# A change to a kernel

A Trainium2 kernel in Tile. Each change is traced through the code before it is run; then its result is given, and at the end why.

## The inputs

From the reference program:

~~~python
D_MODEL = 1024
BATCH = 1
SEQ = 1024
DEPTH = 1
CHUNK = 64
N_META = 16
Q_BLOCK = 128
N_PAD = Q_BLOCK - N_META
PREFIX = N_PAD + N_META
MIX_WIDTH = D_MODEL
RET_HEADS = 4
RET_DV = (MIX_WIDTH // 2) // RET_HEADS
RET_DK = RET_DV // 2
FOX_HEADS = 8
FOX_DH = (MIX_WIDTH // 2) // FOX_HEADS
D_FF = 2816
CONV_W = 3
ROPE_BASE = 10000.0
EPS = 1e-6
NEG = -1e30
RET_QK = RET_HEADS * RET_DK
RET_V = RET_HEADS * RET_DV
FOX_W = FOX_HEADS * FOX_DH
SPLIT_POINTS = (RET_QK, 2 * RET_QK, 2 * RET_QK + RET_V, 2 * RET_QK + 2 * RET_V,
                2 * RET_QK + 2 * RET_V + FOX_W, 2 * RET_QK + 2 * RET_V + 2 * FOX_W,
                2 * RET_QK + 2 * RET_V + 3 * FOX_W)
IN_WIDTH = 2 * RET_QK + 2 * RET_V + 3 * FOX_W + FOX_HEADS
kernel_name = "hymba_retention_fox_convffn_block"
_drawn_inputs = setup_inputs
def setup_inputs(seed: int = 0) -> dict:
    key = jax.random.key(seed)
    ks = jax.random.split(key, 13)
    f32 = jnp.float32
    return {
        "x": jax.random.normal(ks[0], (BATCH, SEQ, D_MODEL), f32),
        "meta_tokens": jax.random.normal(ks[1], (N_META, D_MODEL), f32),
        "attn_norm_g": 1.0 + 0.02 * jax.random.normal(ks[2], (DEPTH, D_MODEL), f32),
        "w_in": jax.random.normal(ks[3], (DEPTH, D_MODEL, IN_WIDTH), f32) * D_MODEL ** -0.5,
        "fox_forget_b": jax.random.uniform(ks[4], (DEPTH, FOX_HEADS), f32, 1.0, 5.0),
        "ret_norm_g": 1.0 + 0.02 * jax.random.normal(ks[5], (DEPTH, RET_V), f32),
        "w_out": jax.random.normal(ks[6], (DEPTH, MIX_WIDTH, D_MODEL), f32) * MIX_WIDTH ** -0.5,
        "ffn_norm_g": 1.0 + 0.02 * jax.random.normal(ks[7], (DEPTH, D_MODEL), f32),
        "w_up": jax.random.normal(ks[8], (DEPTH, D_MODEL, 2 * D_FF), f32) * D_MODEL ** -0.5,
        "conv_w": jax.random.normal(ks[9], (DEPTH, CONV_W, D_FF), f32) * CONV_W ** -0.5,
        "conv_b": 0.02 * jax.random.normal(ks[10], (DEPTH, D_FF), f32),
        "w_down": jax.random.normal(ks[11], (DEPTH, D_FF, D_MODEL), f32) * D_FF ** -0.5,
        "final_norm_g": 1.0 + 0.02 * jax.random.normal(ks[12], (D_MODEL,), f32),
    }
def setup_inputs(seed=0):
    import zlib
    import numpy as np
    out = dict(_drawn_inputs(seed))
    spreads = {}
    factors = {'attn_norm_g': 2.919,
     'ret_norm_g': 6.514,
     'ffn_norm_g': 4.136,
     'conv_b': 6.086,
     'final_norm_g': 2.891}
    for name, (base, spread) in spreads.items():
        noise = np.random.default_rng([zlib.crc32(name.encode()), seed]).standard_normal(out[name].shape)
        drawn = base * np.exp(spread * noise) if base else spread * noise
        out[name] = __import__('jax').numpy.asarray(drawn.astype(out[name].dtype))
    for name, factor in factors.items():
        out[name] = (out[name] * factor).astype(out[name].dtype)
    return out
~~~

## The kernel

This version passes the check below. Parts that the changes do not touch are left out, as marked.

~~~python
from contextlib import ExitStack, nullcontext
import numpy as np
import concourse.bass as bass
import concourse.tile as tile
from concourse import mybir
from concourse.bass import bass_isa
from concourse._compat import with_exitstack
F32 = mybir.dt.float32
F32R = mybir.dt.float32r
AF = mybir.ActivationFunctionType
ALU = mybir.AluOpType
PSUM = bass.MemoryType.PSUM
DRAM = bass.MemoryType.DRAM
P = 128
NM = 16
NF = 1024
NT = NM + NF
Q0 = 14
NQ = NT - Q0
KT = 8
NH_R = 4
NH_F = 8
NFT = 22
EPS = 1e-6
NEG = -1e30
CH_Q = [(0, 342), (342, 342), (684, 342)]
CX_T = [(0, 272), (272, 256), (528, 256), (784, 256)]
CX_Q = [(0, 258), (258, 256), (514, 256), (770, 256)]
TT = [(0, NM)] + [(NM + P * j, P) for j in range(8)]
KTILES = [(P * j, min(P, NT - P * j)) for j in range(9)]
S_AG, S_FG, S_LG, S_RG = 0, 8, 16, 24
S_CW, S_CB, S_FB, S_END = 28, 94, 116, 124
FX = {}
# ... lines 34 to 43 left out
CW = 272
XG = [0, NM + 256, NM+512, NM+768, NT]
# ... lines 46 to 50 left out
RV = 3
# ... lines 52 to 54 left out
NA = 6
NB_ = 0
RB = 2
# ... lines 58 to 68 left out
FCH = [(0, 512), (512, 256), (768, 256)]
SUME = [255, 0, 0]
OUTE = [127, 8, 66]
@with_exitstack
def tile_hymba_block(ctx, tc, xt, xn, wrv0, wrv1, wft, wout, wup, wdn, small, cst, rope, dtab, out):
    nc = tc.nc
    act, dve, pool, pe, sp = nc.scalar, nc.vector, nc.gpsimd, nc.tensor, nc.sync
    def f(t):
        return t.bitcast(F32)
    def mk(es, name, bufs=1, **kw):
        return es.enter_context(tc.tile_pool(name=name, bufs=bufs, reuse_waits="tile", **kw))
    cp = mk(ctx, "const")
    dr = ctx.enter_context(tc.tile_pool(name="dram", bufs=1, space=DRAM))
    eps_ = ExitStack()
    pj = mk(eps_, "psj", 3, space=PSUM)
    pq = mk(eps_, "psq", 3, space=PSUM)
    pv = mk(eps_, "psv", 2, space=PSUM)
    names = {id(pj): "psj", id(pq): "psq", id(pv): "psv"}
    mix_d = [dr.tile([P, NQ], F32, name=f"mix{k}") for k in range(KT)]
    def bank(pl):
        n = names[id(pl)]
        return pl.tile([P, 512], F32, tag=n, name=n)
    sm = cp.tile([P, S_END], F32, name="sm")
    idf = cp.tile([P, P], F32, name="idf")
    idr = cp.tile([P, P], F32R, name="idr")
    ones = cp.tile([P, 1], F32, name="ones")
    epsc = cp.tile([P, 1], F32, name="epsc")
# ... lines 96 to 100 left out
    def split(hi, lo, src, eng_lo):
        act.copy(hi, src)
        eng_lo.tensor_tensor(lo, src, f(hi), op=ALU.subtract)
    def rstd(d, n, src, scale, pl):
        pc, fc = (104, 10) if n == NT else (114, 9)
        ps = bank(pl)
        for c in range(fc):
            pe.matmul(ps[:pc, c:c + 1], lhsT=src[:, c::fc], rhs=ones, start=True, stop=True)
        r = cp.tile([P, 10], F32, tag="rst", name="rst", bufs=2)
        act.activation(r[:pc, :fc], ps[:pc, :fc], AF.Sqrt, bias=epsc[:pc], scale=scale)
        dve.reciprocal(r[:pc, :fc], r[:pc, :fc])
        sp.dma_start(d.rearrange("o (p c) -> (o p) c", c=fc), r[:pc, :fc])
    sp_ = mk(ctx, "st", 2)
    wa = ExitStack()
    xp = mk(wa, "xp")
    def xbuf(ci, name):
        return xp.tile([P, KT * 272 if ci == 0 else 2 * NQ], F32R, tag="x0" if ci == 0 else "xc", name=name,
                       bufs=2 if ci == 0 else 6)
    xc = [[xbuf(ci, f"x{e}{ci}")[:, :KT * (b - a)].rearrange("p (k n) -> p k n", k=KT) for e in "hl"]
          for ci, (a, b) in enumerate(zip(XG, XG[1:]))]
    def X(e, k, a, n):
        ci = max(i for i in range(4) if XG[i] <= a)
        return xc[ci][e][:, k, a - XG[ci]:a - XG[ci] + n]
    wb = ExitStack()
# ... lines 125 to 128 left out
    def stage(nm, dt=F32):
        return sp_.tile([P, NT], dt, tag="st", name=nm)
    def load_ft(name, eng_lo, after=None):
        off = FX[name]
        hs, ls = [], []
        for half in range(2):
            raw = wf.tile([P, 512], F32, tag="raw", name="f_raw", bufs=RB)
            with tc.issue_after(after.ins) if after is not None else nullcontext():
                sp.dma_start(raw, wft[:, off + half * 512:off + (half + 1) * 512])
            h = wg.tile([P, 4, P], F32R, tag="fh", name="f_hi")
# ... lines 139 to 144 left out
        hs, ls = unit
        pss = []
# ... lines 147 to 155 left out
        w_h, w_l = wt[k]
# ... lines 157 to 162 left out
        raw = pool_.tile([P, 520], F32, tag="raw", name="rv_raw", bufs=RV)
# ... lines 164 to 171 left out
        t1, t2, t3, t4 = [bb.tile([P, n], F32, tag=f"fg{i}", name=f"fg{i}") for i in range(4)]
        dve.scalar_tensor_tensor(t1, zf, -1.0, zf, op0=ALU.mult, op1=ALU.max)
        act.activation(t1, t1, AF.Exp, scale=-1.0)
        dve.tensor_scalar(t2, t1, 1.0, None, op0=ALU.add)
# ... lines 176 to 178 left out
        dve.tensor_tensor(t2, t2, t4, op=ALU.add)
# ... lines 180 to 182 left out
        dve.tensor_tensor(t1, t1, t2, op=ALU.mult)
        dve.tensor_scalar(t2, zf, 0.0, None, op0=ALU.min)
        dve.tensor_tensor(t2, t2, t1, op=ALU.subtract)
        tri = bb.tile([P, 2 * P], F32, tag="tri", name="tri")
        sp.dma_start(tri, cst[:, P:3 * P])
        ps = bank(pq)
# ... lines 189 to 219 left out
    def retention(p, wt, ps_first):
# ... lines 221 to 233 left out
        for b in range(4):
# ... lines 235 to 309 left out
            for s in range(2):
# ... lines 311 to 346 left out
                if b < 3:
# ... lines 348 to 353 left out
                    R = rss[s]
# ... lines 355 to 404 left out
    for _ in range(WARM):
        pe.matmul(bank(pv), lhsT=zt[:, 0:P], rhs=zt[:, P:], start=True, stop=True)
# ... lines 407 to 414 left out
        c0, c1 = XG[gi], XG[gi + 1]
# ... lines 416 to 424 left out
        tiles = TT[XT[gi]:XT[gi + 1]]
        n = len(tiles)
        r_ = rts[gi][:, XT[gi]:XT[gi] + n]
        for i, (t0, r) in enumerate(tiles):
# ... lines 429 to 431 left out
        act.activation(r_, r_, AF.Sqrt, bias=epsc, scale=1.0 / 1024)
# ... lines 433 to 457 left out
        ps = bank(pv)
# ... lines 459 to 468 left out
        for ps, (a, n) in proj_t(load_ft(f"rg{h}", (dve, pool)[GL[h]], lx[-1] if h == 0 else None), CX_Q, Q0):
# ... lines 470 to 478 left out
        raw, rc = stage("sraw")[:, :NQ], stage("src")[:, :NQ]
        sp.dma_start(raw, mix_d[k])
        sp.dma_start(rc, ro_d[k].to_broadcast([P, NQ]))
        pool.tensor_tensor(raw, raw, rc, op=ALU.mult)
        sp.dma_start(mixg_d[k], raw)
    EARLY = 6
    units_w = ["fq0", "fk0", "fv0", "fq1", "fk1", "fv1", "rg2", "fq2", "fk2", "fv2", "rg3", "fq3", "fk3", "fv3"] + [f"wo{d}" for d in range(KT)]
    raws, wts, qst, kst = {}, {}, {}, {}
    def w_dma(u):
        if u < len(units_w):
            nm = units_w[u]
            src = wout[int(nm[2])] if nm[:2] == "wo" else wft[:, FX[nm]:FX[nm] + KT * P]
            raws[u] = []
            for hf in range(2):
                n = (NA - 4) * P if nm[:2] == "wo" and int(nm[2]) < EARLY and hf else 512
                raw = wf.tile([P, 512], F32, tag="raw", name="f_raw", bufs=RB)
# ... lines 495 to 510 left out
    pO, pj = (mk(ef, n, 2, space=PSUM) for n in ("psO", "psD"))
# ... lines 512 to 518 left out
    HS = (slice(0, 64), slice(64, P))
# ... lines 520 to 543 left out
                h = wg.tile([P, 4, P], F32R, tag="fh", name="f_hi")
# ... lines 545 to 547 left out
    def v_tiles(vst, p, g0, g1):
        T = bank(pT)
# ... lines 550 to 552 left out
        for a, b, r in ((g0, min(g1, 8), P), (8, g1, NT - 8 * P)):
            if a < b:
                src = T[:r, (a - g0) * P:(b - g0) * P].rearrange("p (j s e) -> p j s e", s=2, e=64)
                hi, lo = vaH[p % 2][:r, a:b, 0::2, :], vaL[p % 2][:r, a:b, 0::2, :]
# ... lines 557 to 570 left out
    mt = {}
    def dense():
        late, c = [], 0
        def add(*x):
# ... lines 575 to 584 left out
        for u, nm in enumerate(units_w):
# ... lines 586 to 589 left out
            chunks = CX_Q if kind in ("fq", "rg") else CX_T
            t0 = Q0 if kind in ("fq", "rg") else 0
# ... lines 592 to 597 left out
            for ci, (a, n) in enumerate(chunks):
                ps = bank(pj)
                for k in range(KT):
                    w_h, w_l = (t[:, k % 4, :] for t in wts[u][k // 4])
# ... lines 602 to 624 left out
        for _, g in late:
# ... lines 626 to 630 left out
    def prep_k(h):
        p, s = divmod(h, 2)
        h_, o_ = HS[s], HS[1 - s]
# ... lines 634 to 643 left out
    def prep_q(h):
        p, s = divmod(h, 2)
        h_, o_ = HS[s], HS[1 - s]
# ... lines 647 to 651 left out
    def max_step(h, j):
        s = h % 2
        t0, R = KTILES[j]
        q_ = Q0 if j == 0 else 0
        w = min(NT, P * j + P)
        for ci, a in enumerate(range(0, w, 512)):
            n = min(512, w - a)
            last = a + n == w
# ... lines 660 to 672 left out
    def max_rows(h, m2):
        s = h % 2
        T = bank(pT)
# ... lines 676 to 682 left out
    def head_units(h):
        us = []
        for ci, (qs, qn) in enumerate(CHUNKS):
# ... lines 686 to 699 left out
    NU = len(units) // NH_F
    pt, po_ = {}, {}
    def part_s(t):
        h, ci, parts = units[t]
        s = h % 2
        ps = bank(pS)
        pf = fp.tile([P, 512], F32, tag="pf", name="pf", bufs=3)
        P2 = fp.tile([P, 2, 512], F32R, tag="P2", name="P2", bufs=4)
        spans = []
        for (i, q0, n, off) in parts:
            t0, r = KTILES[i]
# ... lines 711 to 726 left out
    def part_d(t):
        P2, pf, spans = pt[t]
# ... lines 729 to 731 left out
    def part_v(t):
        h, ci, parts = units[t]
# ... lines 734 to 737 left out
        if (h, ci) not in po_:
            po_[h, ci] = bank(pO)
        po = po_[h, ci]
        for x, (i, q0, n, off) in enumerate(parts):
# ... lines 742 to 750 left out
        h_, o_ = HS[s], HS[1 - s]
# ... lines 752 to 786 left out
    def load_m(k, m):
        raw = f(m)[:, 1, :]
# ... lines 789 to 793 left out
    hres = [dr.tile([P, NQ], F32, name=f"hres{d}") for d in range(EARLY)]
    hst = {}
    def h_load(d):
        if d < EARLY:
            hst[d] = stage("hst")[:, :NQ] if wA[0] is None else wA[0].tile([P, NQ], F32, tag="hst", name="hst", bufs=3)
            sp.dma_start(hst[d], xt[:, d * NT + Q0:(d + 1) * NT])
    def fill(u0):
        pss = {}
        def part(d, ci, ks, first, stop):
            if first:
                pss[ci] = bank(pj)
            ps, (a, n) = pss[ci], CH_Q[ci]
            for k in ks:
                w_h, w_l = (t[:, k % 4, :] for t in wts[u0 + d][k // 4])
                for i, (w_, hl) in enumerate(((w_h, 0), (w_h, 1), (w_l, 0))):
                    pe.matmul(ps[:, :n], lhsT=w_, rhs=mt[k][:, hl, a:a + n],
                              start=(first and k == ks[0] and i == 0), stop=(stop and k == ks[-1] and i == 2))
                    yield 160
            if stop:
                dve.tensor_tensor(hst[d][:, a:a + n], ps[:, :n], hst[d][:, a:a + n], op=ALU.add)
        h_load(0)
        w_dma(u0 + 1)
        for d in range(EARLY):
            h_load(d + 1)
            if d == 0:
                yield from part(d, 0, range(4), True, False)
                yield from part(d, 1, range(4), True, False)
                split_m(4)
                split_m(5)
                yield from part(d, 0, range(4, 6), False, True)
                yield from part(d, 1, range(4, 6), False, True)
            else:
                yield from part(d, 0, range(6), True, True)
                w_split(u0 + d + 1)
                w_dma(u0 + d + 2)
                yield from part(d, 1, range(6), True, True)
# ... lines 830 to 832 left out
            yield from part(d, 2, range(6), True, True)
            sp.dma_start(hres[d], hst[d])
        w_split(u0 + EARLY + 1)
    wA, wb_done = [None], [False]
    ENG = {mybir.EngineType.PE, mybir.EngineType.DVE, mybir.EngineType.Activation, mybir.EngineType.Pool}
    LAG = 3
    so = ExitStack()
    dn = dense()
    done = [0]
    def run(upto):
        while done[0] < upto:
            c = next(dn, 0)
# ... lines 845 to 847 left out
    U = KT * 9 * 160
    V = U
    F = EARLY * 9 * NA * 160
# ... lines 851 to 858 left out
    with tc.manual_schedule(engines=ENG):
        for s_ in range(2):
            rs_ = fp.tile([P, NQ], F32, tag="o", name="rss", bufs=2)
            head_sum(2 + s_, rs_, sqs[s_], slice(0, NQ))
# ... lines 863 to 879 left out
        for t in range(len(units) + LAG):
            h, at = divmod(t, NU)
            if h < 7:
                want = GOAL[h] + (GOAL[h + 1] - GOAL[h]) * (at + 1) // NU
# ... lines 884 to 886 left out
            if h == 6 and at == 4:
                fqs.close()
                wA[0] = mk(fqs, "wA", side="right")
            if h == 6 and at == 4:
                m7 += [mt[7][:, 0, :], mt[7][:, 1, :]]
            if h == 6 and at == 12:
                load_m(6, mt[6])
            if h == 7 and at == 4:
# ... lines 895 to 899 left out
            if 0 < h and at == 6:
                norm1(h - 1)
            if 0 < h and at == 10:
                norm2(h - 1)
            if t < len(units):
                if h < 7:
                    if at == 0 and h > 0:
                        prep_q(h + 1)
                    if at == 1 and h > 0:
                        prep_k(h + 1)
                    for j in range(9):
                        if SPLIT[j] == at:
                            max_step(h + 1, j)
                    if at == SPLIT[8]:
                        m2 = max_end(h + 1)
                    if at == SPLIT[8] + 1:
                        max_rows(h + 1, m2)
            run(want)
            if t - LAG >= 0:
                part_v(t - LAG)
        run(1 << 50)
# ... lines 921 to 939 stand in the diff
        wh = wo.tile([P, CK], F32R, tag="eh", name="wo_h", bufs=2)
# ... lines 941 to 948 stand in the diff
                w_h, w_l = (w_[:, (k - NA) * P:(k - NA + 1) * P] for w_ in w)
# ... lines 950 to 1092 stand in the diff
                pool.tensor_tensor(ot, ot, prs, op=ALU.mult)
# ... lines 1094 to 1128 stand in the diff
    t = np.arange(NT)
    ang = ((t + 112).astype(np.float32)[:, None] * inv[None, :]).astype(np.float32).astype(f64)
    cos, sin = np.cos(ang), np.sin(ang)
    blk0 = np.where(t < NM, NM, NM + 256 * ((t - NM) // 256))
    gam = 1.0 - 2.0 ** (-5.0 - np.arange(NH_R))
    rope = np.zeros((2, P, 9, 384), np.float32)
    for p in range(2):
        ws = [gam[2 * p + s] ** (t - blk0) for s in range(2)]
        ws += [gam[2 * p + s] ** (blk0 + 256 - t) * 0.125 for s in range(2)]
        cw = np.stack([w[:, None] * cos for w in ws], 1)
        sw = np.stack([np.stack([-w[:, None] * sin, w[:, None] * sin], 1) for w in ws], 1)
        row = np.concatenate([cw.reshape(NT, 128), sw.reshape(NT, 256)], 1)
        for j, (t0, r) in enumerate(TT):
            rope[p, :r, j] = row[t0:t0 + r]
    dtab = np.zeros((NH_R, P, 514), np.float32)
    n = np.arange(P)
    for h in range(NH_R):
# ... lines 1146 to 1148 left out
        same = (k // 64) == (q // 64)
        dtab[h, :, 0:128] = gi * np.where(q >= k, 1.0, np.where(same, g ** (2.0 * np.maximum(k - q, 0)), 0.0))
        dtab[h, :, 128:256] = gi
        k, q = np.arange(NM)[:, None], np.arange(Q0, Q0 + 258)[None, :]
# ... lines 1153 to 1157 left out
    return cst, rope.reshape(2, P, 9 * 384), dtab
def _pack(inputs):
    a = {k: np.asarray(v) for k, v in inputs.items()}
    tr = lambda w: w.reshape(-1, P, w.shape[1]).transpose(1, 0, 2)
    xt = tr(np.concatenate([a["meta_tokens"], a["x"][0]], 0).T)
    W = a["w_in"][0]
    c = lambda s, n: list(range(s, s + n))
    pk = lambda cols: tr(W[:, cols]).reshape(P, -1)
    rv = [pk(c(128 * p, 128) + c(256 + 128 * p, 128) + (c(3072, 8) if p == 0 else []) + c(512 + 256 * p, 256))
          for p in range(2)]
# ... lines 1168 to 1174 stand in the diff
                        + [v(a["conv_w"][0][i]) for i in range(3)]
                        + [v(a["conv_b"][0]), np.broadcast_to(a["fox_forget_b"][0], (P, 8))], 1)
    cst, rope, dtab = _tables()
    ar = {"xt": xt.reshape(P, -1), "xn": np.concatenate([a["meta_tokens"], a["x"][0]], 0), "wrv0": rv[0], "wrv1": rv[1], "wft": wft, "wout": wo, "wup": wu, "wdn": wd, "small": sm,
          "cst": cst, "rope": rope, "dtab": dtab}
    return {k: np.ascontiguousarray(x) for k, x in ar.items()}
def kernel(**inputs):
# ... lines 1182 to 1186 left out
    o = nc.dram_tensor("out_0_dram", (NF, NF), F32, kind="ExternalOutput").ap()
# ... lines 1188 to 1191 left out
    return np.ascontiguousarray(got.T).reshape(1, NF, NF)
~~~

## The check

Each version is built for the chip and then run in the instruction-level simulator with its race detector on. The run must end, and the outputs must be finite and agree with the reference within bounds. A version can fail by a data race, a semaphore race, a deadlock, NaN or inf, wrong values, a read of memory that it has not written, or a refusal by the build. The simulator fills memory that was never written with NaN and refuses most reads of bytes that still belong to an earlier tile. Tile gives a tile its slot at its first write; tiles of one tag take their slots in the order in which the code first writes them, while other ready work may be reordered; a deadlock over slots is found when the kernel is built.

## Change 1, to the kernel above

~~~diff
--- before.py
+++ after.py
@@ -921,19 +921,30 @@
     fqs.close()
     fa.close()
     ef.close()
-    pj = mk(ctx, "psj", 3, space=PSUM)
-    pq = mk(ctx, "psq", 3, space=PSUM)
-    pv = mk(ctx, "psv", 2, space=PSUM)
-    names.update({id(pj): "psj", id(pq): "psq", id(pv): "psv"})
-    hr_ = mk(ctx, "hr", side="right")
-    H = [hr_.tile([P, NQ], F32, name=f"H{d}") for d in range(KT)]
-    fh = ExitStack()
-    hp = mk(fh, "hp", side="right")
-    hss = [hp.tile([P, 2, NQ], F32R, name=f"hs{d}") for d in range(KT)]
-    wo = mk(fh, "wo", side="right")
-    acc2 = stage("acc2")[:, :NQ]
+    pa, pb, pc, px = (mk(ctx, n, 2, space=PSUM) for n in ("psa", "psb", "psc", "psx"))
+    names.update({id(pa): "psa", id(pb): "psb", id(pc): "psc", id(px): "psx"})
+    PAIR = ((0, 514, 258, 2), (514, 512, 256, 0))
     ORD = (6, 7, 0, 1, 2, 3, 4, 5)
+    SEQ = (("A11", "B11"), ("S2", "T2"), ("A12", "B21"), ("S3", "T3"), ("S1", "T1"), ("A22", "T4"), ("S4", "B22"))
     CK = (KT - NA) * P
+    KH = NFT // 2
+    bo, ho, hz = (ExitStack() for _ in range(3))
+    b0 = mk(bo, "b0", side="right")
+    h1 = mk(ho, "h1", side="right")
+    wo = mk(ho, "wo", side="right")
+    h0 = mk(hz, "h0", side="right")
+    Hp = [(h0, h1)[p].tile([P, KT, PAIR[p][1]], F32, name=f"Hp{p}") for p in range(2)]
+    hsave = [dr.tile([P, NQ], F32, name=f"hs{d}") for d in range(KT)]
+    ops = [{}, {}]
+    def b_tile(p, nm):
+        if p == 0:
+            ops[p][nm] = b0.tile([P, 2, 4, 258 if nm in ("B11", "B21") else 256], F32R, name=f"B0{nm}")
+        else:
+            n = 256
+            t = xp.tile([P, KT * 272], F32R, tag="x0", name=f"B1{nm}", bufs=2) if nm == "B11" else \
+                xp.tile([P, 2 * NQ], F32R, tag="xc", name=f"B1{nm}", bufs=6)
+            ops[p][nm] = t[:, :8 * n].rearrange("p (h k n) -> p h k n", h=2, k=4)
+        return ops[p][nm]
     def load_w(d):
         raw = wo.tile([P, CK], F32, tag="eraw", name="wo_raw", bufs=2)
         sp.dma_start(raw, wout[d][:, NA * P:])
@@ -941,8 +952,10 @@
         wl = wo.tile([P, CK], F32R, tag="el", name="wo_l", bufs=2)
         split(wh, wl, raw, pool)
         return wh, wl
-    def rest_mm(di, d, w):
-        pss = [bank(pj if di % 2 == 0 else pq) for _ in CH_Q]
+    def rest_mm(p, di, d, w):
+        c0, cw, _, _ = PAIR[p]
+        ch = [(0, 258), (258, 256)] if p == 0 else [(0, 512)]
+        pss = [bank((pa, pb)[di % 2]) for _ in ch]
         k0 = NA if d < EARLY else 0
         for k in range(k0, KT):
             if d < EARLY:
@@ -950,143 +963,457 @@
             else:
                 w_h, w_l = (w_[:, k % 4, :] for w_ in w[k // 4])
             for i, (w_, hl) in enumerate(((w_h, 0), (w_h, 1), (w_l, 0))):
-                for ps, (a, n) in zip(pss, CH_Q):
-                    pe.matmul(ps[:, :n], lhsT=w_, rhs=mt[k][:, hl, a:a + n],
+                for ps, (a, n) in zip(pss, ch):
+                    pe.matmul(ps[:, :n], lhsT=w_, rhs=mt[k][:, hl, c0 + a:c0 + a + n],
                               start=(k == k0 and i == 0), stop=(k == KT - 1 and i == 2))
-        return pss
-    def rest_h(d, pss):
-        for ps, (a, n) in zip(pss, CH_Q):
-            dve.tensor_tensor(H[d][:, a:a + n], ps[:, :n], H[d][:, a:a + n], op=ALU.add)
-        act.activation(hss[d][:, 0, :], H[d], AF.Copy, scale=sm[:, S_FG + d:S_FG + d + 1])
-    def rest_l(d):
-        dve.scalar_tensor_tensor(hss[d][:, 1, :], H[d], sm[:, S_FG + d:S_FG + d + 1], f(hss[d])[:, 0, :],
-                                 op0=ALU.mult, op1=ALU.subtract)
-    def rest_s(d):
+            if k == KT // 2:
+                yield None
+        yield pss, ch
+    accs = [None, None]
+    def rest_h(p, d, r):
+        c0, cw, _, _ = PAIR[p]
+        for ps, (a, n) in zip(*r):
+            hsl = Hp[p][:, d, a:a + n]
+            dve.tensor_tensor(hsl, ps[:, :n], hsl, op=ALU.add)
+        sp.dma_start(hsave[d][:, c0:c0 + cw], Hp[p][:, d, :])
         if d == ORD[0]:
-            act.activation(acc2, H[d], AF.Square)
+            accs[p] = stage("acc")[:, :cw] if p == 0 else wo.tile([P, 512], F32, name="acc1")
+            act.activation(accs[p], Hp[p][:, d, :], AF.Square)
         else:
-            sq = stage("sq3")[:, :NQ]
-            act.activation(sq, H[d], AF.Square)
-            (pool if d in (0, 2) else dve).tensor_tensor(acc2, acc2, sq, op=ALU.add)
-    def up_w(ft):
-        hs, ls = [], []
-        for half in range(2):
-            raw = wu.tile([P, 1024], F32, tag="raw", name="u_raw", bufs=2)
-            h = wu.tile([P, 4, 2, P], F32R, tag="uh", name="u_hi")
-            l = wu.tile([P, 4, 2, P], F32R, tag="ul", name="u_lo")
-            sp.dma_start(raw, wup[ft, :, half * 1024:(half + 1) * 1024])
-            split(h.rearrange("p a b c -> p (a b c)"), l.rearrange("p a b c -> p (a b c)"), raw, pool)
-            hs.append(h)
-            ls.append(l)
-            if ft == 0:
+            sq = stage("sq3")[:, :cw] if p == 0 else bank(pc)
+            act.activation(sq, Hp[p][:, d, :], AF.Square)
+            (dve, pool)[p == 0].tensor_tensor(accs[p], sq, accs[p], op=ALU.add)
+    on = wo.tile([P, P], F32, name="on")
+    def norm(p):
+        starts = [0, 128, 256, 384] + ([386] if p == 0 else [])
+        ps = bank(px)
+        m = len(starts)
+        for j, s_ in enumerate(starts):
+            pe.matmul(ps[:, j:j + 1], lhsT=accs[p][:, s_:s_ + P], rhs=ones, start=True, stop=True)
+        r = wo.tile([P, 5], F32, tag="fr", name="fr", bufs=2)[:, :m]
+        act.activation(r, ps[:, :m], AF.Sqrt, bias=epsc, scale=1.0 / 1024)
+        dve.reciprocal(r, r)
+        dgs = []
+        for j in range(m):
+            dgs.append(wo.tile([P, P], F32, tag="dg", name="dg", bufs=3))
+            dve.tensor_scalar(dgs[-1], idf, r[:, j:j + 1], None, op0=ALU.mult)
+            if j == 2:
                 yield
-        yield hs, ls
-    def up_mm(w, ab, pss, chunks, t0):
-        hs, ls = w
-        for ki, k in enumerate(ORD):
-            wh_, wl_ = hs[k // 4][:, k % 4, ab, :], ls[k // 4][:, k % 4, ab, :]
-            for i, (w_, hl) in enumerate(((wh_, 0), (wh_, 1), (wl_, 0))):
-                for ps, (a, n) in zip(pss, chunks):
-                    pe.matmul(ps[:, :n], lhsT=w_, rhs=hss[k][:, hl, t0 + a:t0 + a + n],
-                              start=(ki == 0 and i == 0), stop=(ki == KT - 1 and i == 2))
-    rb2d = dr.tile([1, NQ], F32, name="rb2_d")
-    ew = []
-    with tc.manual_schedule(engines=ENG):
-        for d in ORD:
-            sp.dma_start(H[d], hres[d] if d < EARLY else xt[:, d * NT + Q0:(d + 1) * NT])
-        for di, d in enumerate(ORD):
-            if di in (0, 1):
-                ew.append(load_w(di))
-                w = wts[units_w.index(f"wo{d}")]
-            else:
-                w = ew.pop(0)
-            pss = rest_mm(di, d, w)
-            if 1 < di and di < EARLY:
-                ew.append(load_w(di))
-            rest_h(d, pss)
-            if di:
-                rest_l(ORD[di - 1])
-                rest_s(ORD[di - 1])
-            if di == 1:
-                wb.close()
-                wu = mk(fh, "wu", 2, side="right")
-                w0 = up_w(0)
-            if di in (4, 5):
-                next(w0)
-        rest_l(ORD[-1])
-        pa0 = [bank(pj) for _ in CH_Q]
-        w0 = next(w0)
-        up_mm(w0, 0, pa0, CH_Q, 0)
-        rest_s(ORD[-1])
-        rstd(rb2d, NQ, acc2, 1.0 / 1024, pv)
-    wa.close()
-    fw = mk(ctx, "fw")
-    rb2 = fw.tile([P, NQ], F32, name="rb2")
-    sp.dma_start(rb2, rb2d.to_broadcast([P, NQ]))
-    def up(ft):
-        if ft == 0:
-            w, pa = w0, pa0
+        pr = bank(px)
+        for j in range(m):
+            o_ = pr[:, j * P:(j + 1) * P] if j < 4 else ps[:, P:2 * P]
+            pe.matmul(o_, lhsT=on, rhs=dgs[j], start=True, stop=True)
+        yield [(pr, 0, 512)] + ([(ps[:, 2 * P - 2:2 * P], 512, 2)] if p == 0 else [])
+    def build(p, prs):
+        c0, cw, n, off = PAIR[p]
+        H_ = Hp[p]
+        c2 = cw - 256
+        def hn(d):
+            for ps, a, w in prs:
+                h = H_[:, d, a:a + w]
+                dve.scalar_tensor_tensor(h, h, sm[:, S_FG + d:S_FG + d + 1], ps[:, :w], op0=ALU.mult, op1=ALU.mult)
+        def hi(t, src):
+            act.copy(t[:, 0], src)
+        def lo(t, src, eng):
+            eng.tensor_tensor(t[:, 1], src, f(t[:, 0]), op=ALU.subtract)
+        half = lambda i, c, w=256: H_[:, 4 * i:4 * i + 4, c:c + w]
+        B11, B12, B21, B22 = (half(i, c) for i in range(2) for c in (off, c2))
+        def raw(nm, i, c, w):
+            t = b_tile(p, nm)
+            src = half(i, c, w)
+            hi(t, src)
+            lo(t, src, pool)
+        def tsub(nm, x, y):
+            v = stage(nm)[:, :1024].rearrange("p (k n) -> p k n", k=4)
+            dve.tensor_tensor(v, x, y, op=ALU.subtract)
+            return v
+        def tput(nm, v):
+            t = b_tile(p, nm)
+            hi(t, v)
+            lo(t, v, dve)
+        for d in range(2):
+            hn(d)
+        yield
+        for d in range(2, 4):
+            hn(d)
+        raw("B11", 0, 0, n)
+        yield
+        T1 = tsub("T1", B12, B11)
+        hn(4)
+        yield
+        for d in range(5, 8):
+            hn(d)
+        yield
+        T2 = tsub("T2", B22, T1)
+        tput("T2", T2)
+        yield
+        raw("B21", 1, 0, n)
+        tput("T1", T1)
+        yield
+        T3 = tsub("T3", B22, B12)
+        tput("T3", T3)
+        yield
+        T4 = tsub("T4", B21, T2)
+        tput("T4", T4)
+        yield
+        raw("B22", 1, c2, 256)
+        yield
+    raws = {}
+    def raw_load(ft, pl):
+        raws[ft] = [pl.tile([P, 2, 512], F32, tag="uraw", name="u_raw", bufs=2) for _ in range(2)]
+        for hf in range(2):
+            sp.dma_start(raws[ft][hf].rearrange("p a b -> p (a b)"), wup[ft, :, hf * 1024:(hf + 1) * 1024])
+    srcs, units_u = {}, {}
+    def sums(ft, nm):
+        r0, r1 = raws[ft]
+        A = {"A11": r0[:, 0], "A21": r0[:, 1], "A12": r1[:, 0], "A22": r1[:, 1]}
+        s_ = srcs.setdefault(ft, dict(A))
+        t = Wr.tile([P, 512], F32, tag=nm, name=nm)
+        x, y, o = {"S1": ("A21", "A22", ALU.add), "S2": ("S1", "A11", ALU.subtract),
+                   "S3": ("A11", "A21", ALU.subtract), "S4": ("A12", "S2", ALU.subtract)}[nm]
+        pool.tensor_tensor(t, s_[x], s_[y], op=o)
+        s_[nm] = t
+    def split_u(t, src, eng):
+        act.copy(t[:, 0], src)
+        eng.tensor_tensor(t[:, 1], src, f(t[:, 0]), op=ALU.subtract)
+    def unit(ft, i):
+        nm = SEQ[i][0]
+        t = Wu.tile([P, 2, 512], F32R, tag="unit", name="unit", bufs=5)
+        split_u(t, srcs[ft][nm], dve)
+        units_u[ft, i] = t
+    BK = {}
+    def prod(ft, i, p):
+        nm = SEQ[i][1]
+        n = 258 if p == 0 and i in (0, 2) else 256
+        key = (ft, p, "ababcbc"[i])
+        new = i in (0, 1, 4)
+        if new:
+            BK[key] = bank({"a": pa, "b": pb, "c": pc}[key[2]])
+        ps = BK[key]
+        w, o = units_u[ft, i], ops[p][nm]
+        for k in range(4):
+            for j, (wi, hl) in enumerate(((0, 0), (0, 1), (1, 0))):
+                pe.matmul(ps[:, :n], lhsT=w[:, wi, k * P:(k + 1) * P], rhs=o[:, hl, k, :],
+                          start=(new and k == 0 and j == 0), stop=(k == 3 and j == 2), skip_group_check=not new)
+    s1t, ats, bts = {}, {}, {}
+    def post(ft, i, p):
+        c0, _, n, off = PAIR[p]
+        B_ = lambda x: BK[ft, p, x][:, off if x == "a" else 0:][:, :256]
+        fr = 512 * p
+        if i == 0:
+            s1t[p] = Wu.tile([P, 256], F32, tag=f"s1{p}", name="s1")
+            act.copy(s1t[p], B_("a"))
+        elif i == 1:
+            if p == 0:
+                ats[ft] = Wu.tile([P, NQ], F32, tag="at", name="at")
+            at = ats[ft]
+            dve.tensor_tensor(at[:, c0 + n:c0 + n + 256], B_("b"), s1t[p], op=ALU.add)
+        elif i == 2:
+            act.copy(ats[ft][:, c0:c0 + n], BK[ft, p, "a"][:, :n])
+        elif i == 3:
+            if p == 0:
+                bts[ft] = Wu.tile([P, NF], F32, tag="bt", name="bt")
+            dve.tensor_tensor(bts[ft][:, fr + 256:fr + 512], B_("b"), s1t[p], op=ALU.add)
+        elif i == 4:
+            x = bts[ft][:, fr + 256:fr + 512]
+            dve.tensor_tensor(x, B_("c"), x, op=ALU.add)
+        elif i == 5:
+            dve.tensor_tensor(bts[ft][:, fr:fr + 256], B_("b"), s1t[p], op=ALU.add)
         else:
-            w = next(up_w(ft))
-            pa = [bank(pj) for _ in CH_Q]
-            up_mm(w, 0, pa, CH_Q, 0)
-        at = fw.tile([P, NQ], F32, tag="at", name="at")
-        for ps, (a, n) in zip(pa, CH_Q):
-            dve.tensor_tensor(at[:, a:a + n], ps[:, :n], rb2[:, a:a + n], op=ALU.mult)
+            x = ats[ft][:, c0 + n:c0 + n + 256]
+            dve.tensor_tensor(x, B_("c"), x, op=ALU.add)
+    cas, us = {}, {}
+    def conv1(ft):
+        at = ats[ft]
         cw = [sm[:, S_CW + 22 * i + ft:S_CW + 22 * i + ft + 1] for i in range(3)]
-        ca = fw.tile([P, NF], F32, tag="ca", name="ca")
+        ca = cas[ft] = stage("ca")[:, :NF]
         act.activation(ca, at[:, 0:NF], AF.Copy, scale=cw[0])
         dve.scalar_tensor_tensor(ca, at[:, 1:1 + NF], cw[1], ca, op0=ALU.mult, op1=ALU.add)
         dve.scalar_tensor_tensor(ca, at[:, 2:2 + NF], cw[2], ca, op0=ALU.mult, op1=ALU.add)
+    u_d = {nm: dr.tile([KH, P, 512], F32, name=f"u{nm}") for nm in ("B11", "B12", "B21", "B22", "T1", "T2", "T3", "T4")}
+    s_d = {nm: dr.tile([KH, P, 512], F32, name=f"w{nm}") for nm in ("S1", "S2", "S3", "S4")}
+    old = {}
+    def t_load(kt):
+        old[kt] = po_s.tile([P, 2, 512], F32, tag="old", name="old")
+        sp.dma_start(old[kt][:, 0], u_d["T1"][kt])
+        sp.dma_start(old[kt][:, 1], u_d["B12"][kt])
+    def conv2(ft):
+        ca = cas.pop(ft)
         act.activation(ca, ca, AF.Silu, bias=sm[:, S_CB + ft:S_CB + ft + 1])
-        chb = [(0, 512), (512, 512)]
-        pb = [bank(pv) for _ in chb]
-        up_mm(w, 1, pb, chb, 2)
-        bt = fw.tile([P, NF], F32, tag="bt", name="bt")
-        for ps, (a, n) in zip(pb, chb):
-            dve.tensor_tensor(bt[:, a:a + n], ps[:, :n], rb2[:, 2 + a:2 + a + n], op=ALU.mult)
-        dve.tensor_tensor(bt, bt, ca, op=ALU.mult)
-        u = fw.tile([P, 2, NF], F32R, tag="u", name="u", bufs=2)
-        act.copy(u[:, 0, :], bt)
-        dve.tensor_tensor(u[:, 1, :], bt, f(u)[:, 0, :], op=ALU.subtract)
-        wraw = fw.tile([P, 1024], F32, tag="draw", name="d_raw")
-        sp.dma_start(wraw, wdn[ft])
-        wh = fw.tile([P, 1024], F32R, tag="dh", name="d_hi", bufs=2)
-        wl = fw.tile([P, 1024], F32R, tag="dl", name="d_lo", bufs=2)
-        split(wh, wl, wraw, pool)
-        return u, wh, wl
-    def down(sts, c0, n, d):
-        ps = bank(pq)
-        for i, (u, wh, wl) in enumerate(sts):
-            w_h, w_l = wh[:, d * P:(d + 1) * P], wl[:, d * P:(d + 1) * P]
-            pe.matmul(ps[:, :n], lhsT=w_h, rhs=u[:, 0, c0:c0 + n], start=(i == 0), stop=False)
-            pe.matmul(ps[:, :n], lhsT=w_h, rhs=u[:, 1, c0:c0 + n], start=False, stop=False)
-            pe.matmul(ps[:, :n], lhsT=w_l, rhs=u[:, 0, c0:c0 + n], start=False, stop=(i == len(sts) - 1))
-        hsl = H[d][:, 2 + c0:2 + c0 + n]
-        dve.tensor_tensor(hsl, hsl, ps[:, :n], op=ALU.add)
-    prev = []
-    for ft in range(NFT):
-        prev.append(up(ft))
-        if 0 < ft < NFT - 1:
-            for d in range(KT):
-                for c0 in (0, 512):
-                    down(prev[:1], c0, 512, d)
-            prev.pop(0)
-    fh.close()
-    es = mk(ctx, "es", 2, side="right")
-    on = es.tile([P, P], F32, name="on", bufs=1)
-    pool.memset(on, 1.0)
-    outs = []
-    def emit(c0, n, ci, pr):
-        if OUTE[ci]:
-            prs = es.tile([P, 512], F32, tag="prs", name="prs")[:, :n]
-            act.copy(prs, pr)
-        m = 512 // n
-        for d in range(KT):
+        u = us[ft] = po_s.tile([P, 2, 512], F32, tag="u", name="u", bufs=2)
+        dve.tensor_tensor(u.rearrange("p a b -> p (a b)"), bts.pop(ft), ca, op=ALU.mult)
+        hi = ft // KH
+        kt = ft % KH
+        for t_ in range(2):
+            sp.dma_start(u_d[f"B{1 + hi}{1 + t_}"][kt], u[:, t_])
+    def tsum(ft):
+        u = us.pop(ft)
+        kt = ft % KH
+        def one(nm, x, y):
+            tg = "T2" if nm == "T1" else nm
+            t = po_s.tile([P, 512], F32, tag=f"{tg}o", name=f"{nm}o")
+            dve.tensor_tensor(t, x, y, op=ALU.subtract)
+            sp.dma_start(u_d[nm][kt], t)
+            return t
+        if ft < KH:
+            one("T1", u[:, 1], u[:, 0])
+        else:
+            o = old.pop(kt)
+            t2 = one("T2", u[:, 1], o[:, 0])
+            one("T3", u[:, 1], o[:, 1])
+            one("T4", u[:, 0], t2)
+    sdt = {}
+    def sd_load(ft):
+        kt, hf = divmod(ft, 2)
+        sdt[0] = sd_buf[:, 0:1024].rearrange("p (a b) -> p a b", a=4)
+        sdt[1] = sd_buf[:, 1024:2048].rearrange("p (a b) -> p a b", a=4)
+        for i in range(2):
+            for dh in range(2):
+                sp.dma_start(sdt[0][:, 2 * i + dh], wdn[kt + KH * i][:, 512 * dh + 256 * hf:512 * dh + 256 * hf + 256])
+    def sd_sum(ft):
+        kt, hf = divmod(ft, 2)
+        A11, A21, A12, A22 = (sdt[0][:, i] for i in range(4))
+        S1, S2, S3, S4 = (sdt[1][:, i] for i in range(4))
+        pool.tensor_tensor(S1, A21, A22, op=ALU.add)
+        pool.tensor_tensor(S2, S1, A11, op=ALU.subtract)
+        pool.tensor_tensor(S3, A11, A21, op=ALU.subtract)
+        pool.tensor_tensor(S4, A12, S2, op=ALU.subtract)
+        for nm, t in zip(("S1", "S2", "S3", "S4"), (S1, S2, S3, S4)):
+            sp.dma_start(s_d[nm][kt][:, 256 * hf:256 * hf + 256], t)
+    DSEQ = (("A11", "B11"), ("S2", "T2"), ("A12", "B21"), ("S3", "T3"), ("S1", "T1"), ("A22", "T4"), ("S4", "B22"))
+    d_raw, d_units, d_next = {}, {}, [0]
+    dp = [None, None]
+    def d_src(nm, kt):
+        if nm[0] == "A":
+            return wdn[kt + KH * (int(nm[2]) - 1)][:, 512 * (int(nm[1]) - 1):512 * int(nm[1])]
+        return (s_d if nm[0] == "S" else u_d)[nm][kt]
+    def d_load(g):
+        if g < 7 * KH and g not in d_raw:
+            i, kt = divmod(g, KH)
+            pl, tg, nb = (Wr, "uraw", 2) if g < 2 else (dp[0], "draw", 6)
+            d_raw[g] = pl.tile([P, 2, 512], F32, tag=tg, name="d_raw", bufs=nb)
+            for x in range(2):
+                sp.dma_start(d_raw[g][:, x], d_src(DSEQ[i][x], kt))
+    def d_unit():
+        g, x = divmod(d_next[0], 2)
+        if g >= 7 * KH:
+            return
+        d_next[0] += 1
+        if x == 0:
+            d_load(g)
+        i, kt = divmod(g, KH)
+        pl, nb = (Wu, 5) if g < 2 else (dp[1], 12)
+        t = pl.tile([P, 2, 512], F32R, tag="unit", name="d_u", bufs=nb)
+        split_u(t, d_raw[g][:, x], dve)
+        d_units[g, x] = t
+        if x == 1:
+            d_raw.pop(g)
+            if dp[0] is not None:
+                d_load(g + 5)
+    X = Y = None
+    def d_mm(g, j, c, n, new):
+        i, kt = divmod(g, KH)
+        a_, b_ = d_units[g, 0], d_units[g, 1]
+        ps = (X, Y)[i in (1, 3, 5)][j]
+        for m, (wi, hl) in enumerate(((0, 0), (0, 1), (1, 0))):
+            pe.matmul(ps[:, c:c + n], lhsT=a_[:, wi, j * P:(j + 1) * P], rhs=b_[:, hl, c:c + n],
+                      start=(new and m == 0), stop=(kt == KH - 1 and m == 2), skip_group_check=i in (2, 3, 5, 6))
+    wz = ExitStack()
+    LA = 3
+    with tc.manual_schedule(engines=ENG):
+        pool.memset(on, 1.0)
+        small = [d for d in ORD if d < EARLY] * 2
+        ew = [load_w(small.pop(0)) for _ in range(2)]
+        def h_loads(p):
+            c0, cw, _, _ = PAIR[p]
+            for d in ORD:
+                sp.dma_start(Hp[p][:, d, :], hres[d][:, c0:c0 + cw] if d < EARLY else
+                             xt[:, d * NT + Q0 + c0:d * NT + Q0 + c0 + cw])
+        def wo_w(d):
+            return ew.pop(0) if d < EARLY else wts[units_w.index(f"wo{d}")]
+        h_loads(0)
+        for di, d in enumerate(ORD):
+            *_, r = rest_mm(0, di, d, wo_w(d))
+            if d < EARLY:
+                ew.append(load_w(small.pop(0)))
+            rest_h(0, d, r)
+            if di == 1:
+                h_loads(1)
+        *_, r = rest_mm(1, 0, 6, wo_w(6))
+        nrm = norm(0)
+        next(nrm)
+        rest_h(1, 6, r)
+        mm = rest_mm(1, 1, 7, wo_w(7))
+        next(mm)
+        bld = build(0, next(nrm))
+        r = next(mm)
+        next(bld)
+        next(bld)
+        rest_h(1, 7, r)
+        wb.close()
+        Wr = mk(wz, "Wr")
+        raw_load(0, Wr)
+        for di, d in enumerate(ORD[2:], 2):
+            *_, r = rest_mm(1, di, d, wo_w(d))
+            if small:
+                ew.append(load_w(small.pop(0)))
+            next(bld, None)
+            if di == 4:
+                next(bld)
+            rest_h(1, d, r)
+            if di == 3:
+                sums(0, "S1")
+                sums(0, "S2")
+        for _ in bld:
+            pass
+        hz.close()
+        Wu = mk(wz, "Wu")
+        unit(0, 0)
+        prod(0, 0, 0)
+        nrm = norm(1)
+        next(nrm)
+        unit(0, 1)
+        sums(0, "S3")
+        sums(0, "S4")
+        prod(0, 1, 0)
+        bld = build(1, next(nrm))
+        sd_buf = xp.tile([P, KT * 272], F32, tag="x0", name="sd", bufs=2)
+        unit(0, 2)
+        post(0, 0, 0)
+        next(bld)
+        next(bld)
+        unit(0, 3)
+        lastp = [(1, 0)]
+        for x, (i, p) in enumerate([(2, 0), (3, 0), (4, 0), (0, 1), (1, 1), (5, 0), (2, 1), (6, 0),
+                                    (3, 1), (4, 1), (5, 1), (6, 1)]):
+            prod(0, i, p)
+            post(0, *lastp.pop())
+            next(bld, None)
+            if x == 0:
+                unit(0, 4)
+            if x == 3:
+                unit(0, 5)
+            if x == 4:
+                unit(0, 6)
+            if x == 7:
+                for _ in bld:
+                    pass
+                ho.close()
+                po_ = mk(bo, "po", side="right")
+                raw_load(1, po_)
+                sums(1, "S1")
+                sums(1, "S2")
+            if x >= 9:
+                unit(1, x - 9)
+            if x == 10:
+                sums(1, "S3")
+            lastp.append((i, p))
+        po_s = po_
+        sd_load(0)
+        for ft in range(1, NFT):
+            pl = (Wr, po_s)
+            for i in range(7):
+                for p in range(2):
+                    prod(ft, i, p)
+                pf, pi = (ft, i - 1) if i else (ft - 1, 6)
+                if (pf, pi) == (0, 6):
+                    post(0, *lastp.pop())
+                else:
+                    for p in range(2):
+                        post(pf, pi, p)
+                if i == 0:
+                    conv1(ft - 1)
+                    if ft + 1 < NFT:
+                        raw_load(ft + 1, pl[(ft + 1) % 2])
+                    if ft >= KH:
+                        t_load(ft - KH)
+                if i == 1:
+                    conv2(ft - 1)
+                    sums(ft, "S4")
+                if i == 2:
+                    tsum(ft - 1)
+                if i == 5:
+                    sd_sum(ft - 1)
+                    sd_load(ft)
+                g = 7 * ft + i + LA
+                if g < 7 * NFT:
+                    unit(*divmod(g, 7))
+                else:
+                    d_unit()
+                if ft + 1 < NFT:
+                    if i in (3, 4, 6):
+                        sums(ft + 1, {3: "S1", 4: "S2", 6: "S3"}[i])
+        post(NFT - 1, 6, 0)
+        post(NFT - 1, 6, 1)
+        conv1(NFT - 1)
+        conv2(NFT - 1)
+        tsum(NFT - 1)
+        sd_sum(NFT - 1)
+        bo.close()
+        do = ExitStack()
+        dp[0] = mk(do, "dr", side="right")
+        dp[1] = mk(do, "du", side="right")
+        for g in range(2, 6):
+            d_load(g)
+        H2 = [xp.tile([P, 2 * NQ], F32, tag="xc", name=f"H{i}", bufs=6)[:, :2 * NF].rearrange("p (a n) -> p a n", a=2)
+              for i in range(4)]
+        H = [H2[d % 4][:, d // 4] for d in range(KT)]
+        H0, H1 = slice(0, 512), slice(512, NF)
+        X = [bank(pl) for pl in (pa, pa, pc, pc)]
+        Y = [bank(pl) for pl in (pb, pb, px, px)]
+        s1d = {}
+        def d_post(i, j):
+            ps = (X, Y)[i in (1, 3, 5)][j]
+            if i == 0:
+                if j % 2 == 0:
+                    s1d[j] = Wu.tile([P, NF], F32, tag="bt", name="s1d") if j else Wu.tile([P, NQ], F32, tag="at", name="s1d")
+                    s1d[j], s1d[j + 1] = s1d[j][:, 0:512], s1d[j][:, 512:1024]
+                act.copy(s1d[j], ps)
+                for d, c in ((j, H1), (4 + j, H0), (4 + j, H1)):
+                    pool.tensor_tensor(H[d][:, c], H[d][:, c], s1d[j], op=ALU.add)
+                return
+            for d, c in {1: [(j, H1)], 2: [(j, H0)], 3: [(4 + j, H1)], 4: [(4 + j, H1)], 5: [(4 + j, H0)]}[i]:
+                dve.tensor_tensor(H[d][:, c], ps, H[d][:, c], op=ALU.add)
+        es = None
+        acs = {}
+        def sq_add(ci, d):
+            c0, n = FCH[ci]
+            hsl = H[d][:, c0:c0 + n]
+            if ci not in acs:
+                acs[ci] = es.tile([P, n], F32, name=f"ac{ci}")
+                act.activation(acs[ci], hsl, AF.Square)
+            else:
+                sq = es.tile([P, 512], F32, tag="sq4", name="sq4", bufs=4)[:, :n]
+                act.activation(sq, hsl, AF.Square)
+                (pool if ci == 0 else dve).tensor_tensor(acs[ci], acs[ci], sq, op=ALU.add)
+        prd = {}
+        def f_norm(ci):
+            c0, n = FCH[ci]
+            m = n // P
+            ps = (pb, px)[ci % 2].tile([P, 512], F32, tag=("psb", "psx")[ci % 2], name="nps")
+            for j in range(m):
+                pe.matmul(ps[:, j:j + 1], lhsT=acs[ci][:, j * P:(j + 1) * P], rhs=ones, start=True, stop=True)
+            r = es.tile([P, 4], F32, tag="fr", name="fr", bufs=3)[:, :m]
+            act.activation(r, ps[:, :m], AF.Sqrt, bias=epsc, scale=1.0 / 1024)
+            dve.reciprocal(r, r)
+            pr = (pb, px)[ci % 2].tile([P, 512], F32, tag=("psb", "psx")[ci % 2], name="pr")[:, :n]
+            for j in range(m):
+                dg = es.tile([P, P], F32, tag="dg", name="dg", bufs=4)
+                dve.tensor_scalar(dg, idf, r[:, j:j + 1], None, op0=ALU.mult)
+                pe.matmul(pr[:, j * P:(j + 1) * P], lhsT=on, rhs=dg, start=True, stop=True)
+            prd[ci] = [pr, None]
+            if OUTE[ci]:
+                prd[ci][1] = es.tile([P, n], F32, name=f"prs{ci}")
+                act.copy(prd[ci][1], pr)
+        fo = {}
+        def f_emit(ci, d):
+            c0, n = FCH[ci]
+            pr, prs = prd[ci]
+            m = 512 // n
             if d % m == 0:
-                o2 = es.tile([P, m, n], F32, tag=f"fo{n}", name="fo", bufs=8)
-            ot = o2[:, d % m, :]
-            hsl = H[d][:, 2 + c0:2 + c0 + n]
+                fo[ci] = es.tile([P, m, n], F32, tag="fo", name="fo", bufs=8)
+            ot = fo[ci][:, d % m, :]
+            hsl = H[d][:, c0:c0 + n]
             g = sm[:, S_LG + d:S_LG + d + 1]
             if OUTE[ci] & (1 << d):
                 act.activation(ot, hsl, AF.Copy, scale=g)
@@ -1094,35 +1421,57 @@
             else:
                 dve.scalar_tensor_tensor(ot, hsl, g, pr, op0=ALU.mult, op1=ALU.mult)
             if d % m == m - 1:
-                sp.dma_start(out[(d + 1 - m) * P:(d + 1) * P, c0:c0 + n].rearrange("(a p) n -> p a n", p=P), o2)
-    for ci, (c0, n) in enumerate(FCH):
-        ac = es.tile([P, 512], F32, tag="ac", name="ac3")[:, :n]
+                sp.dma_start(out[(d + 1 - m) * P:(d + 1) * P, c0:c0 + n].rearrange("(a p) n -> p a n", p=P), fo[ci])
+        NL = 3
+        for g in range(7 * KH):
+            i, kt = divmod(g, KH)
+            if i < 6 or kt < KH - NL:
+                for j in range(4):
+                    d_mm(g, j, 0, 512, i in (0, 1, 4) and kt == 0)
+            if i and kt == 0:
+                for j in range(4):
+                    d_post(i - 1, j)
+            if i == 0 and kt < KT:
+                sp.dma_start(H[kt], hsave[kt][:, 2:])
+            if i == 1 and kt == 4:
+                wz.close()
+                es = mk(do, "es")
+                on = es.tile([P, P], F32, name="on2")
+                pool.memset(on, 1.0)
+            if i == 5 and 2 <= kt < 10:
+                if kt < 6:
+                    sq_add(0, kt - 2)
+                elif kt < 10:
+                    sq_add(1, kt - 2)
+                    sq_add(2, kt - 2)
+            if i == 6:
+                if kt in (1, 2):
+                    sq_add(0, 2 + 2 * kt)
+                    sq_add(0, 3 + 2 * kt)
+                if kt == 3:
+                    f_norm(0)
+                if 4 <= kt < 8:
+                    f_emit(0, 2 * kt - 8)
+                    f_emit(0, 2 * kt - 7)
+            for _ in range(3):
+                if d_next[0] < 2 * (g + 5):
+                    d_unit()
+        for hf in range(2):
+            for j in range(4):
+                for g in range(7 * KH - NL, 7 * KH):
+                    d_mm(g, j, 256 * hf, 256, False)
+                hsl = H[j][:, 512 + 256 * hf:768 + 256 * hf]
+                dve.tensor_tensor(hsl, X[j][:, 256 * hf:256 * hf + 256], hsl, op=ALU.add)
+                sq_add(1 + hf, j)
+                if hf and j == 1:
+                    f_norm(1)
         for d in range(KT):
-            down(prev, c0, n, d)
-            hsl = H[d][:, 2 + c0:2 + c0 + n]
-            if d == 0:
-                act.activation(ac, hsl, AF.Square)
-            else:
-                sq = es.tile([P, 512], F32, tag="sq4", name="sq4", bufs=4)[:, :n]
-                act.activation(sq, hsl, AF.Square)
-                last = (pool if SUME[ci] & (1 << d) else dve).tensor_tensor(ac, ac, sq, op=ALU.add)
-        ps = bank(pj)
-        m = n // P
-        for j in range(m):
-            pe.matmul(ps[:, j:j + 1], lhsT=ac[:, j * P:(j + 1) * P], rhs=ones, start=True, stop=True)
-        r = es.tile([P, 4], F32, tag="fr", name="fr")[:, :m]
-        act.activation(r, ps[:, :m], AF.Sqrt, bias=epsc, scale=1.0 / 1024)
-        dve.reciprocal(r, r)
-        pr = bank(pv)[:, :n]
-        for j in range(m):
-            dg = es.tile([P, P], F32, tag="dg", name="dg", bufs=4)
-            dve.tensor_scalar(dg, idf, r[:, j:j + 1], None, op0=ALU.mult)
-            pe.matmul(pr[:, j * P:(j + 1) * P], lhsT=on, rhs=dg, start=True, stop=True)
-        outs.append((c0, n, ci, pr))
-        if ci in (0, len(FCH) - 1):
-            while outs:
-                with tc.issue_after(last.ins):
-                    emit(*(outs.pop(0)))
+            f_emit(1, d)
+        f_norm(2)
+        for d in range(KT):
+            f_emit(2, d)
+        do.close()
+        wa.close()
 def _tables():
     f64 = np.float64
     inv = (np.float32(1.0) / (np.float32(10000.0) ** (np.arange(32, dtype=np.float32) / np.float32(32)))).astype(np.float32)
@@ -1168,7 +1517,7 @@
     base = {"rg": 1024, "fq": 1536, "fk": 2048, "fv": 2560}
     wft = np.concatenate([pk(c(base[n[:2]] + 128 * int(n[2]), 128)) for n in FX], 1)
     wo = a["w_out"][0].reshape(8, P, 8, P).transpose(2, 1, 0, 3).reshape(8, P, 1024)
-    wu = a["w_up"][0].reshape(8, P, 2, NFT, P).transpose(3, 1, 0, 2, 4).reshape(NFT, P, 2048)
+    wu = a["w_up"][0].reshape(2, 4, P, 2, NFT, P).transpose(4, 2, 0, 3, 1, 5).reshape(NFT, P, 2048)
     wd = a["w_down"][0].reshape(NFT, P, 1024)
     v = lambda x: x.reshape(-1, P).T
     sm = np.concatenate([v(a["attn_norm_g"][0]), v(a["ffn_norm_g"][0]), v(a["final_norm_g"]), v(a["ret_norm_g"][0])]
~~~

### Trace

**Step 1. The hunks.**
- Hunk 1: PSUM becomes `psa`, `psb`, `psc`, `psx`, two banks each. New right-side pools `b0`, `h1`, `h0`, with `wo` now on the stack `ho`; `Hp`, DRAM `hsave`, and `b_tile` (p=1 operands in the `xp` tags `x0`/`xc`).
- Hunk 2: `rest_mm` becomes a generator over token pairs.
- Hunk 3: `norm`, `build`, seven-product up projection (`unit`, `prod`, `post`), conv, DRAM operands `u_d`/`s_d`, seven-product down projection, driver loops, `f_norm`, `f_emit`.
- Hunk 4: the tail, with split last products and pool closes.
- Hunk 5: the host layout of `wup`.

**Step 2. Algebra of the up projection.** The host gives (ft, p, khalf, ab, k, c), so `r0[:, 0]`=A11, `r0[:, 1]`=A21, `r1[:, 0]`=A12, `r1[:, 1]`=A22, as `sums` names them. Banks go "ababcbc".
- C11 is bank a after i=2 (P1+P2).
- C12 is `B_("b")` at i=1 plus s1, then bank c after i=6 (P5+P3).
- C22 is b after i=3 plus s1, then c after i=4.
- C21 is b after i=5 plus s1; since T4 = B21−T2, the plus sign is right.

Does a later product spoil a partial read? `post(i-1)` is issued after `prod(i)`, and prod(i) always uses another bank than i−1. The next write of the read bank comes after the post in code, so Tile orders it. Only i = 0, 1, 4 have `start`, so no other clear touches a live bank.

**Step 3. Columns.** Pair 0 is (0,514,258,2): B11 is 0..257, B12 is 258..513, and T1 uses B11 from column 2. `at` receives 0..257 and 258..513; pair 1 receives 514..769 and 770..1025. `bt` gets 0..511 and 512..1023. The operands B11 and B21 of pair 0 are 258 wide, matching `n` at i in (0, 2). Complete cover.

**Step 4. `norm` with `bufs=3` on `dg`.** Five `dg` tiles are written in code before the first matmul that reads one. Is that a cycle? `dgs[3]` on DVE waits for release of `dgs[0]`, which needs the PE matmul j=0. On PE that stands behind the first half of `rest_mm(1, 1, 7)`, whose pb banks were freed by earlier DVE adds of `rest_h(0, ...)`. That matmul needs only `on` and dgs[0]. So PE advances, frees a slot, and DVE continues; no cycle with per-engine order. For p=1, `unit(0, 1)` precedes dgs[3] on DVE, so `prod(0, 1, 0)` does not wait behind it. The last two columns come from `ps[:, 2 * P - 2:2 * P]`, tokens 512 and 513 of start 386: right.

**Step 5. `build` and the two `st` slots.** T1 and T2 fill both. T3 waits for T1, last read by `tput("T1", T1)`, already issued. T4 reads T2 and needs a slot while T2 lives; T3's readers in `tput("T3", T3)` are earlier, so T3's slot is free. Slots come from a free pool, so this closes.

**Step 6. Transition loop.** Pair 1 operands: B11 exists after the two `next(bld)`, T2 at x=2, B21 and T1 at x=3, T3 at x=4, T4 at x=5, B22 at x=6. Uses: B11 at x=3, T2 at x=4, B21 at x=6, T3 at x=8, T1 at x=9, T4 at x=10, B22 at x=11. All precede. Units have five slots: unit 5 is made at x=3 after `prod(0, 0, 1)` ended unit 0; unit 6 at x=4 after unit 1; unit(1,0) at x=9 after unit 2's x=6. `lastp` ends with (6,1), posted at ft=1, i=0.

**Step 7. Middle and last ft.** At ft, unit index is 7·ft+i+3. S3(ft+1) is made at i=6 and split next ft at i=0; S2 at i=4 and split at i=5; S4 at i=1 and split at i=3. Single-slot S1(ft+1) at i=3 follows `unit(ft, 4)` at i=1. `at` is rewritten at i=2, after `conv1(ft-1)` at i=0; `bt` at i=4, after conv2 at i=1. At ft=12 `t_load(1)` waits for old[0], read by `tsum(11)` at i=2. SP is outside `ENG`, and nothing before that tsum needs this load. At ft=21, i=4..6 call `d_unit` three times, from Wr and Wu slots already released.

**Step 8. Space.** The peak of the changed part is after `Wu` opens while `ho` is still open. Left: xp 2·8704+6·8224=66752, st 8320, printed const about 1728, Wr 8192+8192=16384, Wu 20480+2048+4128+4096=30752; sum 123936. Right: b0 57472, h1 16384, wo 6144+2048+512+64+1536=10304; sum 84160. Total 208096, of the about 208 KiB usable that the Trainium skill's SBUF page gives. The about 4,700 bytes left must hold const tiles in left-out lines; these are not shown. `po` later takes 26624 against `ho`'s 26688. With `wb` open the right side is 100608, below the former 104640. PSUM is 8 banks exactly.

**Step 9. Down projection.** `sdt[0]` index 2i+dh gives A11, A21, A12, A22 in `sd_sum`'s order. `d_src` takes ft half from the column digit and 512 outputs from the row digit. X holds P1, P1+P2, then a fresh P5, P5+P3; Y holds P6, +P7, +P4. `d_post(i-1)` comes one kt into product i, which uses the other set, except i=6 after i=5, where X is written and Y read. The fresh start of X at i=4 follows post(2) at i=3. `H` is loaded at i=0, kt<8, before post(0). `wz.close()` at i=1, kt=4 follows the s1d reads.

Unit counts: at most g..g+4, ten of 12 slots. Raw tiles: at most six. At g=1 units 0..5 exist, enough.

**Step 10. Tail.** Squares of H[0..3] columns 0..511 come at i=5 after post(2); H[4..7] right columns at kt 6..9 after post(4); H[4..7] left at i=6 after post(5). `f_norm(0)` takes both pb slots, freed by post(5); `f_norm(1)` takes px. The Trainium skill's PSUM page says the start flag clears bits and not data, so the column-wise starts in one bank keep earlier columns. The last three kt are finished per half, then added once.

**Step 11. Operands and names.** GpSimd operands are all SBUF; `sq` in `bank(pc)` is added by DVE with one PSUM input. `X`, `small`, `raws`, `on`, `po_` are rebound after their former users have run. `hsave` is stored before `hn` overwrites `Hp`, ordered by Tile.

**Step 12. Forecast.** No fault was found. The riskiest access is the fourth `dg` write against three slots; it is closed by the pr matmul of dgs[0], which waits on nothing later on DVE. Residual risk lies in the unseen const tiles within about 4,700 bytes and in a build-time slot deadlock. A pass is expected.

Verdict before the run: it passes the check (chance of passing: 73 in 100).

### Result

The version passed the check.

## Why change 1 passed

A near version deadlocked:

~~~text
DeadlockException: Deadlock detected!
Tile wo_raw_8053 (needed by I-8054, InstDMACopy from kernel.py::950) is waiting for a slot of tag 'eraw' of pool 'wo' (bufs=2); all of that tag's slots are held by wo_raw_8003, wo_raw_8025.
Tile u_raw_8468 (needed by I-8470, InstDMACopy from kernel.py::1065) is waiting for a slot of tag 'uraw' of pool 'Wr' (bufs=2); all of that tag's slots are held by u_raw_7992, u_raw_7993.
Tile psx_7984 (needed by I-7985, InstActivation from kernel.py::984) is waiting for a slot of tag 'psx' (without tag= or offset=, a tile's tag is its name) of pool 'psx' (bufs=2); all of that tag's slots are held by psx_7917, psx_7956.
[cut]
~~~

From that version to this one:

~~~diff
--- before.py
+++ after.py
@@ -981,5 +981,5 @@
             act.activation(accs[p], Hp[p][:, d, :], AF.Square)
         else:
-            sq = stage("sq3")[:, :cw] if p == 0 else bank(px)
+            sq = stage("sq3")[:, :cw] if p == 0 else bank(pc)
             act.activation(sq, Hp[p][:, d, :], AF.Square)
             (dve, pool)[p == 0].tensor_tensor(accs[p], sq, accs[p], op=ALU.add)
~~~

The place most likely to break was `rest_h(1, 7, r)`, issued between the second and third `next(bld)`. `norm(0)` has taken both `psx` slots: `ps`, and `pr` by `pr = bank(px)`. Both are in `prs`, so `hn(4)` to `hn(7)` still read them, and those DVE instructions come after `rest_h(1, 7, r)`.

In the near version `bank(px)` for `sq` asks for a third `psx` tile. ACT's Square waits for a slot. DVE's add into `accs[1]` waits for that Square, and the `hn` calls that would free the slot stand behind the add in DVE's `manual_schedule` order. The message fits: `psx_7984`, needed by an `InstActivation`, with slots held by `psx_7917` and `psx_7956`, likely `ps` and `pr`. The tiles `u_raw_7992` and `u_raw_7993` number just after it, as `raw_load(0, Wr)` does. The `eraw` and `uraw` waits are likely followers.

With `bank(pc)` the square draws on `psc`, whose first other use is `prod` at i=4, later. Each `sq` is released by the DVE add that follows it, so two slots suffice. The rule, slots held until the last reader plus fixed engine order, comes from the message and the code.

The trace in hindsight. The forecast held, but the deciding slot was not examined. Step 11 touched the line, "`sq` in `bank(pc)` is added by DVE", only for operand legality. Step 4 tested `dg` and never counted the two `psx` tiles; its `dg` reasoning agrees with the pass.

Step 8, "below the former 104640": with the step's own padding it is 33024 + 65792 + 6144 = 104960; the comparison stands. Step 9, "except i=6 after i=5": no exception exists, since X and Y alternate at every product.

Step 8 rested on left-out const lines; the pass settles that space and the feared slot deadlock, for this build. Nothing here was run on a chip.

To carry over. When a new tile is drawn from a PSUM tag under a fixed engine order, list the tiles of that tag still to be read. Where they hold all of that tag's slots, check that at least one of them has no remaining read behind the new tile's own reader on the same engine.
